# A change to a kernel

A Trainium2 kernel in raw Bass. Each change is traced through the code before it is run; then its result is given, and at the end why.

## The inputs

From the reference program:

~~~python
D_MODEL = 2048
BATCH = 1
SEQ = 512
DEPTH = 1
DEC_BATCH = 8
DEC_SEQ = 4
PAST_LEN = 1024
PAGE_SIZE = 128
N_HEADS = 8
HEAD_DIM = 128
ATTN_WIDTH = N_HEADS * HEAD_DIM
ROT_DIM = HEAD_DIM // 4
ROPE_THETA = 500000.0
IDX_HEADS = 16
IDX_DIM = 64
IDX_ROT_DIM = IDX_DIM // 4
TOPK_MAX = 256
Q_BLOCK = 128
POOL_WINDOWS = (2, 4, 8, 16)
N_POOL_GROUPS = len(POOL_WINDOWS)
POOL_WIDTH = D_MODEL - ATTN_WIDTH
POOL_GROUP_DIM = POOL_WIDTH // N_POOL_GROUPS
POOL_STATE = max(POOL_WINDOWS) - 1
MIX_WIDTH = ATTN_WIDTH + POOL_WIDTH
IN_SPLITS = (ATTN_WIDTH, ATTN_WIDTH, ATTN_WIDTH, ATTN_WIDTH,
             IDX_HEADS * IDX_DIM, IDX_DIM, IDX_HEADS, POOL_WIDTH, POOL_WIDTH)
IN_COLS = sum(IN_SPLITS)
DEEPNORM_ALPHA = (2 * DEPTH) ** 0.25
DEEPNORM_BETA = (8 * DEPTH) ** -0.25
LN_EPS = 1e-5
kernel_name = 'hybrid_dsa_pool_decode_step'
_drawn_inputs = setup_inputs
def setup_inputs(seed: int = 0) -> dict:
    key = jax.random.key(seed)
    ks = jax.random.split(key, 13)
    n_pages = PAST_LEN // PAGE_SIZE
    n_pool = (DEC_BATCH * n_pages * 5) // 4
    f32 = jnp.float32
    x_prompt = jax.random.normal(ks[0], (BATCH, SEQ, D_MODEL), f32)
    x_sample = jax.random.normal(ks[1], (DEC_BATCH, DEC_SEQ, D_MODEL), f32)
    cache_k = jax.random.normal(ks[2], (DEPTH, n_pool, PAGE_SIZE, N_HEADS, HEAD_DIM), f32)
    cache_v = jax.random.normal(ks[3], (DEPTH, n_pool, PAGE_SIZE, N_HEADS, HEAD_DIM), f32)
    cache_kidx = jax.random.normal(ks[4], (DEPTH, n_pool, PAGE_SIZE, IDX_DIM), f32)
    state_pool = jax.random.normal(ks[5], (DEPTH, DEC_BATCH, POOL_STATE, POOL_WIDTH), f32)
    page_table = jax.random.permutation(ks[6], n_pool)[:DEC_BATCH * n_pages].reshape(DEC_BATCH, n_pages).astype(jnp.int32)
    col_scale = np.ones((IN_COLS,), np.float32)
    col_scale[2 * ATTN_WIDTH:3 * ATTN_WIDTH] = DEEPNORM_BETA
    w_in = jax.random.normal(ks[7], (DEPTH, D_MODEL, IN_COLS), f32) * (D_MODEL ** -0.5) * jnp.asarray(col_scale)
    w_pool = jax.random.normal(ks[8], (DEPTH, N_POOL_GROUPS, POOL_GROUP_DIM, POOL_GROUP_DIM), f32) * (POOL_GROUP_DIM ** -0.5)
    pool_scale = 1.0 + 0.1 * jax.random.normal(ks[9], (DEPTH, POOL_WIDTH), f32)
    w_out = jax.random.normal(ks[10], (DEPTH, MIX_WIDTH, D_MODEL), f32) * (MIX_WIDTH ** -0.5) * DEEPNORM_BETA
    ln_g = 1.0 + 0.02 * jax.random.normal(ks[11], (DEPTH, D_MODEL), f32)
    ln_b = 0.02 * jax.random.normal(ks[12], (DEPTH, D_MODEL), f32)
    return {'x_prompt': x_prompt, 'x_sample': x_sample, 'cache_k': cache_k, 'cache_v': cache_v,
            'cache_kidx': cache_kidx, 'state_pool': state_pool, 'page_table': page_table,
            'w_in': w_in, 'w_pool': w_pool, 'pool_scale': pool_scale, 'w_out': w_out,
            'ln_g': ln_g, 'ln_b': ln_b}
def setup_inputs(seed=0):
    import zlib
    import numpy as np
    out = dict(_drawn_inputs(seed))
    spreads = {}
    factors = {'cache_k': 3.447,
     'cache_v': 2.674,
     'cache_kidx': 3.067,
     'pool_scale': 3.187,
     'ln_g': 2.904,
     'ln_b': 2.906}
    for name, (base, spread) in spreads.items():
        noise = np.random.default_rng([zlib.crc32(name.encode()), seed]).standard_normal(out[name].shape)
        drawn = base * np.exp(spread * noise) if base else spread * noise
        out[name] = __import__('jax').numpy.asarray(drawn.astype(out[name].dtype))
    for name, factor in factors.items():
        out[name] = (out[name] * factor).astype(out[name].dtype)
    return out
~~~

## The kernel

This version passes the check below. Parts that the changes do not touch are left out, as marked.

~~~python
from contextlib import ExitStack
import concourse.bass as bass
from concourse import mybir
ALU = mybir.AluOpType
ACT = mybir.ActivationFunctionType
AX = mybir.AxisListType
F32 = mybir.dt.float32
F32R = mybir.dt.float32r
BF16 = mybir.dt.bfloat16
I32 = mybir.dt.int32
P = 128
D = 2048
KC = D // P
NP_ = 512
NB = 8
NT = 4
NS = NB * NT
T = NP_ + NS
HT = T // 2
TT = NP_ // P
H = 8
IH = 16
ID = 64
PAGES = 8
PAST = PAGES * P
L = PAST + NS
TOPK_P = 128
TOPK_S = 256
ROUND = 8
# ... lines 30 to 39 left out
PICKED = -3e38
# ... lines 41 to 43 left out
TRI = [0, 128, 384, 768, 1280]
TILE_A, TILE_C, TILE_B, TILE_D = 1, 9, 41, 57
# ... lines 46 to 52 left out
        self.slot, self.full, self.free, self.read = slot, before + 1, before + 1, before + 2
def turn(n, slots, i=None, per=0):
    assert per % slots == 0
    return Turn(n % slots, n // slots if i is None else i * (per // slots) + n // slots)
# ... lines 57 to 59 left out
    def stage(self, names, banks, times=1):
        assert times == 1 or len(names) % len(banks) == 0, len(names)
        step = len(names) // len(banks)
        table = {name: (banks[k % len(banks)], self.used[banks[k % len(banks)]] + k // len(banks))
                 for k, name in enumerate(names)}
        assert len(table) == len(names)
        for k in range(len(names)):
            self.used[banks[k % len(banks)]] += times if times == 1 else 0
        for b in banks if times > 1 else ():
            self.used[b] += times * step
        def at(name, i=None, ago=0):
            b, n = table[name]
            return Turn(b, n if i is None else i * step + (n - ago * step))
        return at
class Steps:
    def __init__(self, eng, sem):
        self.eng, self.sem, self.done, self.i, self.per = eng, sem, 0, None, 0
    def value(self):
        return self.done if self.i is None else self.i * self.per + self.done
    def step(self, ins):
        ins.then_inc(self.sem, 1)
        self.done += 1
    def wait(self):
        self.eng.wait_ge(self.sem, self.value())
    def enter(self, i, per):
        self.i, self.per, self.start = i, per, self.done
    def leave(self, times):
        assert self.done - self.start == self.per, (self.done - self.start, self.per)
        self.done, self.i = self.start + times * self.per, None
def layer_program(nc, x_prompt, x_sample, cache_k, cache_v, cache_kidx, state_pool, page_table,
                  w_in, w_pool, pool_scale, w_out, ln_g, ln_b, square, idx_rot, head_rot, windows,
                  y_prompt, y_sample, p_k, p_v, p_kidx, p_pool, s_k, s_v, s_kidx, s_pool):
    ds = bass.ds
    ctx = ExitStack()
    with ctx:
        def sem(name):
            return ctx.enter_context(nc.semaphore(name))
        def sems(name, n):
            return [sem(f"{name}{j}") for j in range(n)]
        def sb(name, shape, dt=F32, where=ctx):
            return where.enter_context(nc.sbuf_tensor(name, shape, dt))
# ... lines 101 to 113 left out
        ident, causal, newmask = sq[:, 0:P], sq[:, P:2 * P], sq[0:NS, 256:288]
        pageT = sb("pageT", [1, NB * PAGES], I32)
        halfscale = sb("halfscale", [P, H])
        stat = sb("stat", [P, 32])
        outer = ExitStack()
        scoreS = sb("scoreS", [NS, L], F32, outer)
        scoreP = sb("scoreP", [P, TRI[4] - P], F32, outer)
# ... lines 121 to 123 left out
        top8 = sb("top8", [P, 3, 8], F32, outer)
        with ExitStack() as s:
            xnat = sb("xnat", [P, TT, D], F32, s)
            xnatS = sb("xnatS", [NS, D], F32, s)
        with ExitStack() as s:
# ... lines 129 to 131 left out
            wiB = sb("wiB", [P, IH, NS], F32, s)
            relu = sb("relu", [P, 2, 512], F32, s)
            kiPage = sb("kiPage", [P, NB * PAGES, ID], F32, s)
# ... lines 135 to 139 left out
            kiN = sb("kiN", [P, 5, ID], F32, s)
        with ExitStack() as s:
            qT = sb("qT", [P, 2, T], F32, s)
            kT = sb("kT", [P, 2, T], F32, s)
            vN = sb("vN", [P, 2, TT, P], F32, s)
            kN = sb("kN", [P, 5, P], F32, s)
            gate = sb("gate", [P, 2, T], F32, s)
            tanhC = sb("tanhC", [P, T], F32, s)
            prob = sb("prob", [P, TRI[4]], F32, s)
# ... lines 149 to 159 stand in the diff
            win = sb("win", [P, 2, UW], F32, s)
            pooledS = sb("pooledS", [P, 2, NS], F32, s)
            wp = sb("wp", [P, 2, 256], F32, s)
            hist = sb("hist", [NB * HIST, 2, P], F32, s)
# ... lines 164 to 169 stand in the diff
            bn = sb("bn", [P, 5, 4, 6], F32, s)
# ... lines 171 to 178 left out
        wiD = nc.dram_tensor("wiD", [IH, NS], F32, kind="Internal").ap()
# ... lines 180 to 182 left out
        stage_free = sems("stage_free", 2)
        tile_ready = sems("tile_ready", 2)
        acc_copied = sems("acc_copied", 2)
        bank_full = {j: sem(f"bank_full{j}") for j in four}
        bank_free = {j: sem(f"bank_free{j}") for j in four}
# ... lines 188 to 192 left out
        x_in = sems("x_in", TT)
# ... lines 194 to 197 left out
        wi_out = sem("wi_out")
        wi_back = sem("wi_back")
        qi_ready = sem("qi_ready")
# ... lines 201 to 203 left out
        kip_in = sem("kip_in")
# ... lines 205 to 208 left out
        prob_ready = sem("prob_ready")
        dve_steps = sem("dve_steps")
        kn_sent = sem("kn_sent")
        vn_sent = sems("vn_sent", 2)
        c_done = sem("c_done")
        drop_out = sem("drop_out")
# ... lines 215 to 221 stand in the diff
        exps_ready = sem("exps_ready")
        probS_ready = sem("probS_ready")
        hist_in = sems("hist_in", 2)
        wtab_in = sem("wtab_in")
# ... lines 226 to 236 left out
        kidx_sent = sem("kidx_sent")
        spool_sent = sem("spool_sent")
        y_sent = sem("y_sent")
        banks = Banks(four)
        xb = banks.stage([f"x{t}{q}" for t in range(TT + 1) for q in range(4)], four)
        ab = banks.stage(["wi"], four)
# ... lines 243 to 249 stand in the diff
            return [f"{u}{X}" for u in ("P0", "P1", "O0", "P2", "O1", "P3", "O2", "O3")]
        cb = banks.stage(["v0", "vs0", "v1", "vs1", "k0", "ks0", "S00", "S10", "S20", "S30", "k1", "ks1",
# ... lines 252 to 254 left out
        bb = banks.stage([*key_uses("a", 0, 9), "h0", *key_uses("a", 9, 13), "h1", *key_uses("a", 13, 16), "Sna", "u0",
# ... lines 256 to 259 left out
        def bank_wait(eng, b):
            eng.wait_ge(bank_full[b.slot], b.full)
            return bank[b.slot]
        def stand_alone(eng):
            eng.sem_inc(apart, 1)
# ... lines 265 to 268 left out
        def _(sp):
            def load_unit(view, half, col, t, width=P):
                if not (isinstance(t.free, int) and t.free == 1):
                    sp.wait_ge(stage_ready[t.slot], t.free - 1)
                    stand_alone(sp)
                sp.dma_start(rawW[:, t.slot, :, 0:width],
                             view[:, half * HU:(half + 1) * HU, ds(col, width)]).then_inc(w_landed[t.slot], 16)
# ... lines 276 to 290 stand in the diff
                sp.wait_ge(bank_free[b.slot], b.read)
            with sp.Fori(0, 4) as i:
                for n in range(4):
# ... lines 294 to 300 stand in the diff
            with sp.Fori(0, 3) as i:
                for j, (col, X) in enumerate(order):
                    load_tile(w_view, col + (2 * i + X) * P, TILE_C + 2 + j, i, 8)
            for j, (col, X) in enumerate(order[:6]):
# ... lines 305 to 313 stand in the diff
                    b = bb("m1s", g, ago=1)
                    sp.wait_ge(bank_full[b.slot], b.full)
                    stand_alone(sp)
                    sp.wait_ge(un_sent, 64 * g + 32)
                    for j in range(2):
# ... lines 319 to 341 stand in the diff
                    if tile < 4:
                        load_unit(w_view, half, GB0 + (2 * g + tile - 2) * P, t)
                    elif last:
                        load_unit(wo_view, half, (tile - 4) * P, t)
# ... lines 346 to 355 stand in the diff
                    for p in range(4):
# ... lines 357 to 369 stand in the diff
            for name in ("m1p", "m1s"):
                b = bb(name, GROUPS - 1)
                sp.wait_ge(bank_free[b.slot], b.read)
            sp.wait_ge(un_sent, 32 * (2 * GROUPS + 1))
            for t in range(TT):
                sp.dma_start(y[:, t, :], x_prompt[0, t * P:(t + 1) * P, :]).then_inc(y_in, 16)
# ... lines 376 to 409 left out
        def _(act):
            def high(tile, half, i=None, per=0, width=P):
                t = turn(2 * tile + half, 4, i, 2 * per)
                act.wait_ge(w_landed[t.slot], 16 * t.full)
                if half == 0:
                    act.wait_ge(stage_free[t.slot // 2], t.free)
                elif not (isinstance(t.free, int) and t.free == 1):
                    act.wait_ge(tile_ready[t.slot // 2], t.free - 1)
                act.activation(wH[:, t.slot, :, 0:width], rawW[:, t.slot, :, 0:width],
                               ACT.Copy).then_inc(high_ready[t.slot], 1)
# ... lines 420 to 424 left out
                return ap.rearrange("p (a t) -> p a t", a=2)
# ... lines 426 to 432 stand in the diff
            act.dma_start(halfscale[:], pool_scale[0].rearrange("(j p) -> p j", p=P), allow_slow_non_contiguous=True).then_inc(consts_in, 16)
# ... lines 434 to 450 left out
            act.activation(halves(kiT[0:ID, :]), src[0:ID], ACT.Copy).then_inc(copied, 1)
            high(2, 0)
            act.wait_ge(ki_ready, 1)
# ... lines 454 to 462 stand in the diff
                act.activation(relu[0:rows, t.slot, 0:n], src[0:rows, 0:n], ACT.Relu).then_inc(relu_full[t.slot], 1)
            with act.Fori(0, 4) as i:
                names = rt("r0") + rt("r1")
                for j in range(2):
                    high(TILE_A + j + 2, 0, i, 2)
                    for n in range(6 * j, 6 * j + 6):
                        before = rb(names[n - 2], i) if n >= 2 else rb(names[n + 10], i, ago=1)
                        rectify(rb(names[n], i), before, (int(names[n][-1]) + 1) * P, P, turn(n, 2, i, 12))
# ... lines 471 to 481 stand in the diff
                rectify(zb(name), behind[n], (int(name[-1]) + 1) * P, P, turn(RT + n, 2))
# ... lines 483 to 495 stand in the diff
                rectify(zb(f"R{n}"), behind[-3], 512, P, turn(RS + n, 2))
                if n + 2 < NB:
# ... lines 498 to 500 left out
            act.wait_ge(bank_free[b.slot], b.read)
            act.wait_ge(kidx_sent, 32)
            with act.Fori(0, 4) as i:
                def values(X):
                    b = cb(f"v{X}", i)
                    src = bank_wait(act, b)
                    act.wait_ge(vn_sent[X], 32 * i + 32)
                    out_of(b, vN[:, X, :, :].rearrange("p t d -> p (t d)"), src[:])
                    b2 = cb(f"vs{X}", i)
                    out_of(b2, vS[:, ds(2 * i + X, 1), :].rearrange("p a d -> p (a d)"), bank_wait(act, b2)[0:NS, 0:P])
                    act.wait_ge(bank_free[b.slot], b.read)
                    act.dma_start(p_v[0, 0, :, ds(2 * i + X, 1), :].rearrange("(t p) a d -> p t (a d)", p=P),
                                  vN[:, X, :, :]).then_inc(vn_sent[X], 16)
                    act.wait_ge(bank_free[b2.slot], b2.read)
                    act.dma_start(s_v[0, :, :, ds(2 * i + X, 1), :].rearrange("b t a d -> (b t) (a d)"),
                                  vS[:, ds(2 * i + X, 1), :].rearrange("p a d -> p (a d)")).then_inc(vn_sent[X], 16)
                def keys(X):
                    b, b2 = cb(f"k{X}", i), cb(f"ks{X}", i)
                    src = bank_wait(act, b)
# ... lines 520 to 525 stand in the diff
                    act.wait_ge(bank_free[b2.slot], b2.read)
                    act.dma_start(s_k[0, :, :, ds(2 * i + X, 1), :].rearrange("b t a d -> (b t) (a d)"),
# ... lines 528 to 530 left out
                def exps(X):
                    for t in range(TT):
                        b = cb(f"S{t}{X}", i)
                        act.wait_ge(bank_free[b.slot], b.read)
# ... lines 535 to 542 stand in the diff
                            bank_wait(act, cb(f"O{t - 2}{X}", i))
                        out_of(b, probT[:, t % 2, 0:t + 1, :].rearrange("p s t -> p (s t)"), src[:, 0:(t + 1) * P])
                for j in range(8):
# ... lines 546 to 550 left out
                        sample_part(gateS, 0, gate)
# ... lines 552 to 565 stand in the diff
                        exps(1)
                    src, copied = projected(TILE_C + j, i, 8)
                    if j in (2, 7):
                        act.activation(halves(tanhC[:]), src, ACT.Tanh, scale=0.5)
# ... lines 570 to 589 stand in the diff
                        b = bb(f"K{n}{'ab'[X]}", g)
                        out_of(b, kPT[:, 0, :, :].rearrange("p h k -> p (h k)"), bank_wait(act, b)[:])
# ... lines 592 to 598 left out
                def copy_tile(t):
                    src, copied = projected(TILE_B + t, g, 4)
                    if t < 2:
                        if t == 0:
                            bank_wait(act, bb("m1s", g, ago=1))
                        act.activation(U[:, t, HIST:HIST + HT], src[:, 0, :], ACT.Copy)
                        act.activation(U[:, t, HIST + HT:HIST + NP_], src[:, 1, 0:NP_ - HT], ACT.Copy)
                        act.activation(newU[:, t, :], src[:, 1, NP_ - HT:HT], ACT.Copy)
                        act.activation(sample_view(U[:, t], HIST, UE),
                                       src[:, 1, NP_ - HT:HT].rearrange("p (b r) -> p b r", b=NB),
                                       ACT.Copy).then_inc(copied, 1)
                    else:
                        if t == 3:
                            act.wait_ge(gate_ready, H + 2 * g + 1)
                        act.activation(halves(rot[:]), src, ACT.Tanh, scale=0.5)
                        act.activation(halves(raw[:, t - 2]), src, ACT.Copy).then_inc(copied, 1)
                def last_rows(t):
# ... lines 616 to 620 left out
                    act.wait_ge(bank_free[b.slot], b.read)
                    col = ds((2 * g + t) * P, P)
                    act.dma_start(p_pool[0, 0, :, col], uN[0:HIST, 0, :]).then_inc(un_sent, 16)
# ... lines 624 to 643 stand in the diff
                    src = bank_wait(act, b)
# ... lines 645 to 672 left out
            for t in range(TT + 1):
                n = P if t < TT else NS
                act.activation(y[0:n, t, :], y[0:n, t, :], ACT.Identity, bias=stat[0:n, 8 + t:9 + t],
# ... lines 676 to 682 stand in the diff
                pe.sem_inc(s, 2)
# ... lines 684 to 704 left out
            def take(b):
                pe.wait_ge(bank_free[b.slot], b.free)
                return bank[b.slot]
            def full(b, last):
                last.then_inc(bank_full[b.slot], 1)
# ... lines 710 to 738 left out
            def index_products(bank_of, names, slot):
                for name in names:
                    e, t = int(name[-2]), int(name[-1])
                    b = bank_of(name)
                    part = slice(ID * e, ID * e + ID)
                    full(b, pe.matmul(take(b)[:, 0:(t + 1) * P], raw[part, slot, t * P:(t + 1) * P],
                                      kiT[part, 0:(t + 1) * P], start=True, stop=True))
# ... lines 746 to 753 left out
            def pages_turned(n):
                b = zb(f"T{n}")
                dst = take(b)
                for a in range(PAGES // 2):
                    at = n * PAGES + 2 * a
                    last = pe.transpose(dst[:, a * P:(a + 1) * P], kiPage[:, at:at + 2, :].rearrange("p a d -> p (a d)"), ident)
                full(b, last)
# ... lines 761 to 768 stand in the diff
                last = pe.transpose(dst[:, t * ID:(t + 1) * ID], kiT[0:ID, t * P:(t + 1) * P], ident[0:ID, 0:ID])
# ... lines 770 to 775 stand in the diff
                b, b2 = zb(f"T{n}"), zb(f"R{n}")
                dst = take(b2)
                pe.wait_ge(bank_free[b.slot], b.read)
# ... lines 779 to 797 left out
            with pe.Fori(0, 4) as i:
# ... lines 799 to 806 left out
                def scores(X):
                    for t in range(TT):
# ... lines 809 to 840 stand in the diff
                        copied(TILE_C + j - 1, i, 8)
# ... lines 842 to 847 left out
                        scores(0)
# ... lines 849 to 861 stand in the diff
                def key_pages(X, beside):
                    def turned(n):
                        pair, hp = n // 4, n % 4
                        k = turn(4 * X + pair, 2, g, 8)
                        if hp == 0:
                            pe.wait_ge(k_in[k.slot], 32 * k.full)
                        b = bb(f"K{n}{'ab'[X]}", g)
                        dst = take(b)
# ... lines 870 to 876 stand in the diff
                        b, st = bb(f"K{n}{'ab'[X]}", g), b67(f"S{pair // 2}{'ab'[X]}", g)
                        pe.wait_ge(bank_free[b.slot], b.read)
# ... lines 879 to 882 left out
                        for e in range(2):
                            h = 2 * hp + e
# ... lines 885 to 892 stand in the diff
                    for n in range(16):
# ... lines 894 to 904 left out
                def probs_turned(X):
                    b = bb(f"Pt{'ab'[X]}", g)
                    dst = take(b)
                    pe.wait_ge(probS_ready, 2 * g + X + 1)
                    stand_alone(pe)
                    for p in range(PAGES):
                        pe.transpose(dst[:, p * NS:(p + 1) * NS], probS[:, p * P:(p + 1) * P], ident[0:NS, 0:NS])
                    full(b, pe.transpose(dst[0:NS, PAGES * NS:(PAGES + 1) * NS], probS[:, PAST:L], ident[0:NS, 0:NS]))
# ... lines 913 to 1009 left out
        def _(dve):
# ... lines 1011 to 1046 left out
            def add_head(b, before, t, r, h):
                sc = scoreP[:, TRI[t] - P:TRI[t + 1] - P]
# ... lines 1049 to 1073 left out
            for b in behind[-3:]:
                dve.wait_ge(bank_free[b.slot], b.read)
# ... lines 1076 to 1081 stand in the diff
                dve.wait_ge(relu_full[r.slot], r.full)
                cols = slice(n * NT, (n + 1) * NT)
                v = relu[:, r.slot, :].rearrange("p (g h t) -> p g h t", g=PAGES, h=IH)
                own.step(dve.tensor_tensor(v, v, wiB[:, :, cols].unsqueeze(1).to_broadcast([P, PAGES, IH, NT]), ALU.mult))
# ... lines 1086 to 1091 stand in the diff
            own.step(dve.tensor_tensor(v, v, wiB[0:NS], ALU.mult))
            own.wait()
# ... lines 1094 to 1102 left out
            dve.wait_ge(bank_free[b.slot], b.read)
            def pick(scores, top):
                own.wait()
                stand_alone(dve)
                own.step(dve.max(top, scores))
# ... lines 1108 to 1125 stand in the diff
            dve.wait_ge(consts_in, 32)
            own.step(dve.tensor_scalar(halfscale[:], halfscale[:], 0.5, None, ALU.mult))
            rounds = TOPK_S // ROUND // 4
            with dve.Fori(0, 4) as i:
# ... lines 1130 to 1133 left out
                def softmax(X):
                    for t in range(TT):
# ... lines 1136 to 1138 left out
                        dve.tensor_tensor_reduce(prob[:, TRI[t]:TRI[t + 1]], src[:, 0:(t + 1) * P],
                                                 keepP[:, TRI[t]:TRI[t + 1]], -SCALE, 3e38, ALU.add, ALU.min,
                                                 stat[:, t:t + 1]).then_inc(bank_free[b.slot], 1)
                    for t in range(TT):
                        dve.wait_ge(exp_ready, 8 * i + 4 * X + t + 1)
                        own.step(dve.reciprocal(stat[:, 16 + t:17 + t], stat[:, 8 + t:9 + t]))
# ... lines 1145 to 1152 stand in the diff
                                                 bank_wait(dve, b)[:, 0:P], 0.5, gate[:, X, cols],
                                                 ALU.mult, ALU.mult).then_inc(bank_free[b.slot], 1)
# ... lines 1155 to 1167 left out
                pick_keys(rounds - 6)
# ... lines 1169 to 1188 stand in the diff
                def queries(X):
                    dve.tensor_copy(qPad[:, X, :].rearrange("p (h c) -> p h c", h=H)[:, :, 0:NT],
                                    qS[:, :, ds((2 * g + X) * NT, NT)]).then_inc(pad_ready, 1)
# ... lines 1192 to 1196 left out
                def softmax(X):
# ... lines 1198 to 1204 left out
                    dve.wait_ge(bank_free[b.slot], b.read)
                    dve.tensor_reduce(stat[0:NS, 20:21], stat[0:NS, 16:19], AX.X, ALU.min).then_inc(max_ready, 1)
                    dve.wait_ge(exps_ready, 2 * g + X + 1)
                    own.step(dve.reciprocal(stat[0:NS, 22:23], stat[0:NS, 21:22]))
                    own.wait()
                    dve.tensor_scalar(probS[:], probS[:], stat[0:NS, 22:23], None, ALU.mult
# ... lines 1211 to 1216 stand in the diff
                        dst = win[:, lv % 2, :]
                        own.step(dve.scalar_tensor_tensor(dst[:, lo:UW], src[:, lo - w:UW - w], wtab[:, ds(g * WT + lv, 1)],
                                                          src[:, lo:UW], ALU.mult, ALU.add))
                        own.wait()
# ... lines 1221 to 1354 left out
~~~

## The check

Each version is built for the chip and then run in the instruction-level simulator with its race detector on. The run must end, and the outputs must be finite and agree with the reference within bounds. A version can fail by a data race, a semaphore race, a deadlock, NaN or inf, wrong values, a read of memory that it has not written, or a refusal by the build. The simulator fills memory that was never written with NaN and refuses most reads of bytes that still belong to an earlier tile. The race detector takes semaphore waits and drains, with what follows from them, as order. Queue order serves between TensorE's matmuls and transposes, except in the row-tile case below; on another engine it does not order a compute instruction's write after an earlier compute instruction's read, whatever the distance. It also counts as data races, when nothing orders them, two engines on one PSUM bank and 32-partition quadrant, reads included; two matmuls from different row tiles of one tiling mode into one bank and quadrant; and two Pool instructions in which different Q7 cores both read or both write the same 16 partitions, the cores being counted from each operand's start partition. A wait on an engine's compute instruction covers its earlier compute instructions. Most reads of SBUF or PSUM bytes last written under another tensor's name are refused, padding included.

## Change 1, to the kernel above

~~~diff
--- before.py
+++ after.py
@@ -149,11 +149,10 @@
             probT = sb("probT", [P, 2, TT, P], F32, s)
         outer.close()
         with ExitStack() as s:
-            kPage = sb("kPage", [P, 4, H, P], F32, s)
+            probS = sb("probS", [NS, L], F32, s)
             vPage = sb("vPage", [P, 4, H, P], F32, s)
             kPT = sb("kPT", [P, 2, 2, 2 * P], F32, s)
             qPad = sb("qPad", [P, 2, H * (NS + NT)], F32, s)
-            probS = sb("probS", [NS, L], F32, s)
             probST = sb("probST", [P, PAGES, NS], F32, s)
             probSTn = sb("probSTn", [NS, NS], F32, s)
             U = sb("U", [P, 2, UW], F32, s)
@@ -164,6 +163,7 @@
             uN = hist[0:NS]
             newU = sb("newU", [P, 2, NS], F32, s)
             wtab = sb("wtab", [P, GROUPS * WT], F32, s)
+            kPage = sb("kPage", [P, 2, 2, H, P], F32, s)
             outS = probS[0:NT, 0:H * P].rearrange("p (h d) -> p h d", h=H)
         with ExitStack() as s:
             y = sb("y", [P, 5, D], F32, s)
@@ -215,7 +215,6 @@
         mask_in = sems("mask_in", 2)
         pad_ready = sem("pad_ready")
         k_in = sems("k_in", 2)
-        k_free = sems("k_free", 2)
         v_in = sems("v_in", 4)
         v_free = sems("v_free", 4)
         max_ready = sem("max_ready")
@@ -243,7 +242,7 @@
         def rt(place):
             return [f"{place}{e}{t}" for e in range(2) for t in (1, 2, 3)]
         rb = banks.stage([*rt("r0"), *rt("r1")], four, 4)
-        zb = banks.stage(["T0", "T1", *rt("z"), "ki", "kis", *(u for n in range(NB) for u in (f"R{n}", f"T{n + 2}")
+        zb = banks.stage(["T0", "T1", "ki", "kis", *rt("z"), *(u for n in range(NB) for u in (f"R{n}", f"T{n + 2}")
                                                                if u not in ("T8", "T9"))], four)
         nb = banks.stage(["Rn", "S0", "S1", "Sn"], four)
         def c_uses(X):
@@ -276,15 +275,17 @@
             def load_tile(view, col, tile, i=None, per=0):
                 for half in range(2):
                     load_unit(view, half, col, turn(2 * tile + half, 4, i, 2 * per))
-            sp.dma_start(xnat[:, 0, :], x_prompt[0, 0:P, :]).then_inc(x_in[0], 16)
+            for t in range(2):
+                sp.dma_start(xnat[:, t, :], x_prompt[0, t * P:(t + 1) * P, :]).then_inc(x_in[t], 16)
             for half in range(2):
                 load_unit(w_view, half, KI0, turn(half, 4), KW)
             sp.dma_start(pageT[:], page_table.rearrange("(a b) c -> a (b c)", a=1)).then_inc(pages_in, 16)
             sp.dma_start(s_pool[0, :, 0:HIST - NT, :], state_pool[0, :, NT:HIST, :]).then_inc(spool_sent, 16)
             sp.wait_ge(pages_in, 16)
-            def load_page(cache, dst, index, done):
+            def page_number(cache, index):
                 stand_alone(sp)
-                page = sp.value_load(pageT[0:1, ds(index, 1)], min_val=0, max_val=cache.shape[0] - 1)
+                return sp.value_load(pageT[0:1, ds(index, 1)], min_val=0, max_val=cache.shape[0] - 1)
+            def load_page(cache, dst, page, done):
                 sp.dma_start(dst, cache[ds(page, 1)].rearrange("a p n -> p (a n)")).then_inc(done, 16)
             for q in range(4):
                 b = xb(f"x{TT}{q}")
@@ -294,7 +295,8 @@
                     load_unit(w_view, n % 2, QI0 + (2 * i + n // 2) * P, turn(2 * TILE_A + n, 4, i, 4))
                     for p in range(4):
                         at = 16 * i + (4 * n + p)
-                        load_page(cache_kidx[0], kiPage[:, ds(at, 1), :].rearrange("p a d -> p (a d)"), at, kip_in)
+                        load_page(cache_kidx[0], kiPage[:, ds(at, 1), :].rearrange("p a d -> p (a d)"),
+                                  page_number(cache_kidx[0], at), kip_in)
             for j in range(2):
                 load_tile(w_view, V0 + j * P, TILE_C + j)
             order = ((GA0, 0), (K0, 0), (Q0, 0), (K0, 1), (Q0, 1), (GA0, 1), (V0, 2), (V0, 3))
@@ -305,9 +307,24 @@
                 load_tile(w_view, col + (6 + X) * P, TILE_C + 26 + j)
             for j in range(2):
                 load_tile(w_view, U0 + j * P, TILE_B + j)
-            sp.wait_ge(c_done, 1)
             ck = cache_k[0].rearrange("n p h d -> n p (h d)")
             cv = cache_v[0].rearrange("n p h d -> n p (h d)")
+            def key_pages(g, X, pair):
+                t = turn(4 * X + pair, 2, g, 8)
+                pages = [page_number(ck, (2 * g + X) * PAGES + (2 * pair + e)) for e in range(2)]
+                if pair >= 2:
+                    b = bb(f"K{4 * pair - 5}{'ab'[X]}", g)
+                else:
+                    b = bb(f"K{4 * pair + 11}a", g) if X else bb(f"K{4 * pair + 11}b", g, ago=1)
+                sp.wait_ge(bank_full[b.slot], b.full)
+                for e in range(2):
+                    load_page(ck, kPage[:, 1 - t.slot, e, :, :].rearrange("p h d -> p (h d)"), pages[e], k_in[t.slot])
+            b = nb("Sn")
+            sp.wait_ge(bank_free[b.slot], b.read)
+            sp.wait_ge(kidx_sent, 32)
+            key_pages(0, 0, 0)
+            sp.wait_ge(c_done, 1)
+            key_pages(0, 0, 1)
             sp.dma_start(wtab[:], windows).then_inc(wtab_in, 16)
             def group(g, last):
                 def pool_loads():
@@ -319,23 +336,18 @@
                         sp.dma_start(hist[:, j, :], state_pool[0].rearrange("b r c -> (b r) c")[:, ds((2 * g + j) * P, P)]
                                      ).then_inc(hist_in[j], 16)
                     sp.dma_start(wp[:], w_pool[0, ds(g, 1)].rearrange("g (c p) d -> p (g c) d", p=P)).then_inc(wp_in, 16)
-                def key_pages(X, pair):
-                    t = turn(4 * X + pair, 2, g, 8)
-                    sp.wait_ge(k_free[t.slot], t.free)
-                    for e in range(2):
-                        load_page(ck, kPage[:, 2 * t.slot + e, :, :].rearrange("p h d -> p (h d)"),
-                                  (2 * g + X) * PAGES + 2 * pair + e, k_in[t.slot])
                 def mask(X):
                     b = bb("OTa", g) if X else bb("OTb", g, ago=1)
                     sp.wait_ge(bank_full[b.slot], b.full)
+                    sp.wait_ge(drop_out, 16)
                     stand_alone(sp)
                     sp.dma_start(probS[:], dropD[ds((2 * g + X) * NT, NT), :].unsqueeze(0).to_broadcast([H, NT, L])
                                  ).then_inc(mask_in[X], 16)
                 def value_page(X, p):
                     t = turn(8 * X + p, 4, g, 16)
+                    page = page_number(cv, (2 * g + X) * PAGES + p)
                     sp.wait_ge(v_free[t.slot], t.free)
-                    load_page(cv, vPage[:, t.slot, :, :].rearrange("p h d -> p (h d)"),
-                              (2 * g + X) * PAGES + p, v_in[t.slot])
+                    load_page(cv, vPage[:, t.slot, :, :].rearrange("p h d -> p (h d)"), page, v_in[t.slot])
                 def unit(j):
                     tile, half = 2 + j // 2, j % 2
                     t = turn(2 * (TILE_B + tile) + half, 4, g, 8)
@@ -346,10 +358,11 @@
                     else:
                         load_unit(w_view, half, U0 + (2 * g + 2 + tile - 4) * P, t)
                 for X in range(2):
-                    key_pages(X, 0)
-                    key_pages(X, 1)
-                    if not X:
+                    if X == 0:
                         pool_loads()
+                    else:
+                        key_pages(g, 1, 0)
+                        key_pages(g, 1, 1)
                     unit(4 * X)
                     if X:
                         unit(5)
@@ -357,13 +370,16 @@
                         value_page(X, p)
                     if not X:
                         unit(1)
-                    key_pages(X, 2)
+                    key_pages(g, X, 2)
                     unit(4 * X + 2)
-                    key_pages(X, 3)
+                    key_pages(g, X, 3)
                     mask(X)
                     unit(4 * X + 3)
                     for p in range(4, PAGES):
                         value_page(X, p)
+                if not last:
+                    for pair in range(2):
+                        key_pages(g + 1, 0, pair)
             with sp.Fori(0, GROUPS - 1) as g:
                 group(g, False)
             group(GROUPS - 1, True)
@@ -426,7 +442,7 @@
             def out_of(b, dst, src):
                 act.activation(dst, src, ACT.Copy).then_inc(bank_free[b.slot], 1)
             act.dma_start(sq[:], square).then_inc(square_in, 16)
-            for t in range(1, TT):
+            for t in range(2, TT):
                 act.dma_start(xnat[:, t, :], x_prompt[0, t * P:(t + 1) * P, :]).then_inc(x_in[t], 16)
             act.dma_start(xnatS[:], x_sample.rearrange("b t d -> (b t) d")).then_inc(xs_in, 16)
             act.dma_start(headrot[:], head_rot).then_inc(consts_in, 16)
@@ -454,9 +470,6 @@
             act.dma_start(kiT[ID:P, :], kiT[0:ID, :]).then_inc(ki_twice, 16)
             high(2, 1)
             act.dma_start(wiD, wiT[ID:KW, NP_:T]).then_inc(wi_out, 16)
-            act.wait_ge(wi_out, 16)
-            act.dma_start(wiB[:].rearrange("p h t -> p (h t)"),
-                          wiD.rearrange("h t -> (h t)").partition_broadcast(P)).then_inc(wi_back, 16)
             def rectify(b, before, n, rows, t):
                 src = bank_wait(act, b)
                 act.wait_ge(bank_free[before.slot], before.read)
@@ -471,11 +484,18 @@
                     src, copied = projected(TILE_A + j, i, 2)
                     act.activation(halves(raw[:, j]), src, ACT.Copy).then_inc(copied, 1)
                     high(TILE_A + j + 2, 1, i, 2)
+            act.wait_ge(wi_out, 16)
+            act.dma_start(wiB[:].rearrange("p h t -> p (h t)"),
+                          wiD.rearrange("h t -> (h t)").partition_broadcast(P)).then_inc(wi_back, 16)
             def pages_turned(n):
                 b = zb(f"T{n}")
                 out_of(b, kiPT[:, n % 2, :, :].rearrange("p a k -> p (a k)"), bank_wait(act, b)[:])
             for n in range(2):
                 pages_turned(n)
+            bk = zb("ki")
+            out_of(bk, kiN[:, 0:TT, :].rearrange("p a b -> p (a b)"), bank_wait(act, bk)[:, 0:TT * ID])
+            bks = zb("kis")
+            out_of(bks, kiN[0:NS, TT, :], bank_wait(act, bks)[0:NS, 0:ID])
             behind = [rb("r112", 3), rb("r113", 3)]
             for n, name in enumerate(rt("z")):
                 behind.append(zb(name))
@@ -483,13 +503,9 @@
             act.wait_ge(qis_near, 1)
             act.dma_start(qiS[ID:P, 1, 0:IH:2, :], qiN[0:ID]).then_inc(qis_far, 16)
             act.dma_start(qiS[0:ID, 0, 1:IH:2, :], qiN[ID:P]).then_inc(qis_far, 16)
-            b = zb("ki")
-            out_of(b, kiN[:, 0:TT, :].rearrange("p a b -> p (a b)"), bank_wait(act, b)[:, 0:TT * ID])
-            b2 = zb("kis")
-            out_of(b2, kiN[0:NS, TT, :], bank_wait(act, b2)[0:NS, 0:ID])
-            act.wait_ge(bank_free[b.slot], b.read)
+            act.wait_ge(bank_free[bk.slot], bk.read)
             act.dma_start(p_kidx[0, 0].rearrange("(t p) d -> p t d", p=P), kiN[:, 0:TT, :]).then_inc(kidx_sent, 16)
-            act.wait_ge(bank_free[b2.slot], b2.read)
+            act.wait_ge(bank_free[bks.slot], bks.read)
             act.dma_start(s_kidx[0].rearrange("b t d -> (b t) d"), kiN[0:NS, TT, :]).then_inc(kidx_sent, 16)
             for n in range(NB):
                 behind.append(zb(f"R{n}"))
@@ -520,6 +536,8 @@
                     act.wait_ge(kn_sent, 64 * i + 32 * X + 32)
                     out_of(b, kN[:, 0:TT, :].rearrange("p t d -> p (t d)"), src[:])
                     out_of(b2, kN[0:NS, TT, :], bank_wait(act, b2)[0:NS, 0:P])
+                def keys_out(X):
+                    b, b2 = cb(f"k{X}", i), cb(f"ks{X}", i)
                     act.wait_ge(bank_free[b.slot], b.read)
                     act.dma_start(p_k[0, 0, :, ds(2 * i + X, 1), :].rearrange("(t p) a d -> p t (a d)", p=P),
                                   kN[:, 0:TT, :]).then_inc(kn_sent, 16)
@@ -535,8 +553,8 @@
                         pr = prob[:, TRI[t]:TRI[t + 1]]
                         act.activation(pr, pr, ACT.Exp, bias=stat[:, t:t + 1], scale=-1.0,
                                        accum_out=stat[:, 8 + t:9 + t]).then_inc(exp_ready, 1)
-                def probs_turned(X):
-                    for t in range(TT):
+                def probs_turned(X, tiles=range(TT)):
+                    for t in tiles:
                         b = cb(f"P{t}{X}", i)
                         src = bank_wait(act, b)
                         if t >= 2:
@@ -552,14 +570,16 @@
                     if j == 4:
                         keys(0)
                         sample_part(kS, 0, kT)
+                        keys_out(0)
                     if j == 5:
                         act.wait_ge(head_ready, 4 * i + 3)
                         sample_part(qS, 0, qT)
                         exps(0)
                     if j == 6:
                         keys(1)
+                        probs_turned(0, (0, 1))
                         sample_part(kS, 1, kT)
-                        probs_turned(0)
+                        keys_out(1)
                     if j == 7:
                         act.wait_ge(head_ready, 4 * i + 5)
                         sample_part(qS, 1, qT)
@@ -570,20 +590,21 @@
                     dst = {0: raw[:, 0], 1: raw[:, 1], 2: raw[:, 0], 3: kT[:, 0], 4: qT[:, 0], 5: kT[:, 1],
                            6: qT[:, 1], 7: raw[:, 1]}[j]
                     act.activation(halves(dst), src, ACT.Copy).then_inc(copied, 1)
+                    if j == 6:
+                        probs_turned(0, (2, 3))
                     high(TILE_C + j + 2, 1, i, 8)
+                probs_turned(1)
                 act.wait_ge(gate_ready, 2 * i + 2)
                 sample_part(gateS, 1, gate)
-                probs_turned(1)
             for t in range(TT):
                 b = cb(f"O{t}1", 3)
                 act.wait_ge(bank_free[b.slot], b.read)
             act.wait_ge(kn_sent, 32 * (H + 1))
             for X in range(2):
                 act.wait_ge(vn_sent[X], 32 * (H // 2 + 1))
+            act.activation(stat[:, 30:31], halfscale[:, 0:1], ACT.Copy).then_inc(c_done, 1)
             act.wait_ge(drop_ready, 1)
             act.dma_start(dropD, scoreS[:]).then_inc(drop_out, 16)
-            act.wait_ge(drop_out, 16)
-            act.activation(stat[:, 30:31], halfscale[:, 0:1], ACT.Copy).then_inc(c_done, 1)
             with act.Fori(0, GROUPS) as g:
                 def keys_copied(X, lo, hi):
                     for n in range(lo, hi, 2):
@@ -624,20 +645,20 @@
                     act.dma_start(s_pool[0, :, HIST - NT:HIST, col], uN[:, 1, :]).then_inc(un_sent, 16)
                 for X in range(2):
                     keys_copied(X, 0, 9)
-                    high(TILE_B + 2 * X + 2, 0, g, 4)
                     if X == 0:
                         history(0)
                     else:
                         last_rows(1)
+                    high(TILE_B + 2 * X + 2, 0, g, 4)
                     keys_copied(X, 10, 13)
                     if X == 0:
                         history(1)
                     keys_copied(X, 14, 16)
-                    copy_tile(2 * X)
-                    high(TILE_B + 2 * X + 2, 1, g, 4)
                     act.wait_ge(max_ready, 2 * g + X + 1)
                     act.activation(probS[:], probS[:], ACT.Exp, bias=stat[0:NS, 20:21], scale=-1.0,
                                    accum_out=stat[0:NS, 21:22]).then_inc(exps_ready, 1)
+                    copy_tile(2 * X)
+                    high(TILE_B + 2 * X + 2, 1, g, 4)
                     if X == 0:
                         last_rows(0)
                     b = bb(f"Pt{'ab'[X]}", g)
@@ -676,7 +697,7 @@
                                scale=stat[0:n, t:t + 1]).then_inc(norm_ready, 1)
         @block.tensor
         def _(pe):
-            for s in (*stage_free, *acc_copied, *bank_free.values(), *k_free, *v_free):
+            for s in (*stage_free, *acc_copied, *bank_free.values(), *v_free):
                 pe.sem_inc(s, 1)
             pe.sem_inc(head_ready, 1)
             for s in (pooled_ready,):
@@ -761,8 +782,6 @@
             pe.wait_ge(kip_in, 16 * NB * PAGES)
             for n in range(2):
                 pages_turned(n)
-            pe.wait_ge(qi_ready, H + 1)
-            index_products(zb, rt("z"), 1)
             b = zb("ki")
             dst = take(b)
             for t in range(TT):
@@ -770,6 +789,8 @@
             full(b, last)
             b = zb("kis")
             full(b, pe.transpose(take(b)[0:NS, 0:ID], kiT[0:ID, NP_:T], ident[0:ID, 0:ID]))
+            pe.wait_ge(qi_ready, H + 1)
+            index_products(zb, rt("z"), 1)
             pe.wait_ge(qis_near, 1)
             pe.wait_ge(qis_far, 32)
             for n in range(NB):
@@ -809,32 +830,22 @@
                         b = cb(f"S{t}{X}", i)
                         full(b, pe.matmul(take(b)[:, 0:(t + 1) * P], qT[:, X, t * P:(t + 1) * P],
                                           kT[:, X, 0:(t + 1) * P], start=True, stop=True))
-                def attend(X):
-                    bv = cb(f"v{X}", i)
+                def turned(X, t):
+                    b = cb(f"P{t}{X}", i)
+                    dst = take(b)
+                    pe.wait_ge(prob_ready, 8 * i + 4 * X + t + 1)
+                    for s in range(t + 1):
+                        last = pe.transpose(dst[:, s * P:(s + 1) * P], prob[:, TRI[t] + s * P:TRI[t] + (s + 1) * P], ident)
+                    full(b, last)
+                def values_of(X, t):
+                    bv, bp, b = cb(f"v{X}", i), cb(f"P{t}{X}", i), cb(f"O{t}{X}", i)
+                    dst = take(b)
                     pe.wait_ge(bank_free[bv.slot], bv.read)
-                    def turned(t):
-                        b = cb(f"P{t}{X}", i)
-                        dst = take(b)
-                        pe.wait_ge(prob_ready, 8 * i + 4 * X + t + 1)
-                        for s in range(t + 1):
-                            last = pe.transpose(dst[:, s * P:(s + 1) * P], prob[:, TRI[t] + s * P:TRI[t] + (s + 1) * P], ident)
-                        full(b, last)
-                    def values_of(t):
-                        bp, b = cb(f"P{t}{X}", i), cb(f"O{t}{X}", i)
-                        dst = take(b)
-                        pe.wait_ge(bank_free[bp.slot], bp.read)
-                        for s in range(t + 1):
-                            last = pe.matmul(dst[:, 0:P], vN[:, X, s, :], probT[:, t % 2, s, :],
-                                             start=(s == 0), stop=(s == t))
-                        full(b, last)
-                    turned(0)
-                    turned(1)
-                    values_of(0)
-                    turned(2)
-                    values_of(1)
-                    turned(3)
-                    values_of(2)
-                    values_of(3)
+                    pe.wait_ge(bank_free[bp.slot], bp.read)
+                    for s in range(t + 1):
+                        last = pe.matmul(dst[:, 0:P], vN[:, X, s, :], probT[:, t % 2, s, :],
+                                         start=(s == 0), stop=(s == t))
+                    full(b, last)
                 for j in range(8):
                     unit(TILE_C + j, 0, i, 8)
                     if j in (1, 2):
@@ -849,13 +860,27 @@
                     if j == 6:
                         pe.wait_ge(head_ready, 4 * i + 4)
                         by_token("k", 1, kT[:, 1])
-                        attend(0)
+                        turned(0, 0)
+                        turned(0, 1)
                     if j == 7:
+                        values_of(0, 2)
+                        values_of(0, 3)
                         pe.wait_ge(head_ready, 4 * i + 5)
                         scores(1)
                     unit(TILE_C + j, 1, i, 8)
-                attend(1)
-            pe.wait_ge(c_done, 1)
+                    if j == 6:
+                        values_of(0, 0)
+                        turned(0, 2)
+                        values_of(0, 1)
+                        turned(0, 3)
+                turned(1, 0)
+                turned(1, 1)
+                values_of(1, 0)
+                turned(1, 2)
+                values_of(1, 1)
+                turned(1, 3)
+                values_of(1, 2)
+                values_of(1, 3)
             with pe.Fori(0, GROUPS) as g:
                 def quarter(X, n):
                     unit(TILE_B + 2 * X + n // 4, n // 2 % 2, g, 4, quarters=(n % 2,))
@@ -870,7 +895,7 @@
                         for e in range(2):
                             for a in range(2):
                                 last = pe.transpose(dst[:, (2 * e + a) * P:(2 * e + a + 1) * P],
-                                                    kPage[:, 2 * k.slot + a, 2 * hp + e, :], ident)
+                                                    kPage[:, 1 - k.slot, a, 2 * hp + e, :], ident)
                         full(b, last)
                     def products(n):
                         pair, hp = n // 4, n % 4
@@ -885,8 +910,6 @@
                             last = pe.matmul(bank[st.slot][0:NS, pair % 2 * 256:pair % 2 * 256 + 256],
                                              qPad[:, X, h * NS:(h + 1) * NS], kPT[:, n % 2, e, :],
                                              start=(h == 0), stop=(h == H - 1))
-                            if h == H - 2:
-                                last.then_inc(k_free[turn(4 * X + pair, 2).slot], 1)
                         if n % 8 == 7:
                             full(st, last)
                     turned(0)
@@ -1076,6 +1099,16 @@
             for t in (1, 2, 3):
                 at = TRI[t + 1] - 2 * P
                 own.step(dve.tensor_tensor(scoreP[:, at:at + P], scoreP[:, at:at + P], causal, ALU.add))
+            def pick_prompt():
+                tiles = [scoreP[:, TRI[t] - P:TRI[t + 1] - P] for t in (1, 2, 3)]
+                own.wait()
+                stand_alone(dve)
+                for n, sc in enumerate(tiles):
+                    own.step(dve.max(top8[:, n, :], sc))
+                own.wait()
+                stand_alone(dve)
+                for n, sc in enumerate(tiles):
+                    own.step(dve.match_replace(sc, top8[:, n, :], sc, PICKED))
             dve.wait_ge(wi_back, 16)
             for n in range(NB):
                 r, b = turn(RS + n, 2), zb(f"R{n}")
@@ -1086,6 +1119,7 @@
                 own.wait()
                 dve.tensor_reduce(scoreST[:, :, cols], v.rearrange("p g h t -> p g t h"), AX.X, ALU.add
                                   ).then_inc(bank_free[b.slot], 1)
+                pick_prompt()
             r = turn(RS + NB, 2)
             dve.wait_ge(relu_full[r.slot], r.full)
             v = relu[0:NS, r.slot, :].rearrange("p (h t) -> p h t", h=IH)
@@ -1108,18 +1142,10 @@
                 own.wait()
                 stand_alone(dve)
                 own.step(dve.match_replace(scores, top, scores, PICKED))
-            tiles = [scoreP[:, TRI[t] - P:TRI[t + 1] - P] for t in (1, 2, 3)]
-            with dve.Fori(0, TOPK_P // ROUND) as i:
+            with dve.Fori(0, TOPK_P // ROUND - NB) as i:
                 own.enter(i, 6)
-                own.wait()
-                stand_alone(dve)
-                for n, sc in enumerate(tiles):
-                    own.step(dve.max(top8[:, n, :], sc))
-                own.wait()
-                stand_alone(dve)
-                for n, sc in enumerate(tiles):
-                    own.step(dve.match_replace(sc, top8[:, n, :], sc, PICKED))
-                own.leave(TOPK_P // ROUND)
+                pick_prompt()
+                own.leave(TOPK_P // ROUND - NB)
             own.wait()
             own.step(dve.tensor_scalar(keepP[:, P:TRI[4]], scoreP[:], PICKED / 1.5, MASKED, ALU.is_gt, ALU.mult))
             own.step(dve.tensor_copy(keepP[:, 0:P], causal))
@@ -1145,8 +1171,8 @@
                         own.wait()
                         pr = prob[:, TRI[t]:TRI[t + 1]]
                         dve.tensor_scalar(pr, pr, stat[:, 16 + t:17 + t], None, ALU.mult).then_inc(prob_ready, 1)
-                def gated(X):
-                    for t in range(TT):
+                def gated(X, tiles):
+                    for t in tiles:
                         b = cb(f"O{t}{X}", i)
                         cols = slice(t * P, (t + 1) * P)
                         dve.scalar_tensor_tensor(mixed[:, ds(2 * i + X, 1), cols].rearrange("p a t -> p (a t)"),
@@ -1169,20 +1195,20 @@
                 softmax(0)
                 rotated(5, kT, 1)
                 dve.wait_ge(gate_ready, 2 * i + 1)
-                gated(0)
+                gated(0, (0, 1))
                 rotated(6, qT, 1)
+                gated(0, (2, 3))
                 softmax(1)
                 copied(TILE_C + 7, i, 8)
                 make_gate(1)
                 dve.wait_ge(gate_ready, 2 * i + 2)
-                gated(1)
+                gated(1, range(TT))
                 own.leave(4)
             own.wait()
             dve.tensor_scalar(scoreS[:], scoreS[:], PICKED / 1.5, MASKED, ALU.is_gt, ALU.mult).then_inc(drop_ready, 1)
             dve.wait_ge(c_done, 1)
             own.step(dve.memset(U[:, :, 0:HIST], 0.0))
             own.step(dve.memset(qPad[:], 0.0))
-            dve.wait_ge(wtab_in, 16)
             own.wait()
             with dve.Fori(0, GROUPS) as g:
                 own.enter(g, 2 * 6)
@@ -1211,6 +1237,7 @@
                                       ).then_inc(probS_ready, 1)
                 def pool_inputs(t):
                     copied(TILE_B + t, g, 4)
+                    dve.wait_ge(wtab_in, 16)
                     u, src = U[:, t, :], U[:, t, :]
                     for lv in range(4):
                         lo, w = (2 << lv) - 1, 1 << lv
~~~

### Trace

1. Hunks in order.
- SBUF: `probS` moves to the front of the group scope and `kPage` to the end, as `[P, 2, 2, H, P]`.
- `k_free` goes.
- `zb` puts `ki`, `kis` before `z`.
- SP: x tile 1 moves here. `page_number` is split from `load_page`. `key_pages` waits on `bank_full` of K uses, and pair 0 of group 0 is loaded before `c_done`. `mask` waits on `drop_out`. Next-group pairs 0 and 1 are loaded at the group end.
- ACT: the `wiB` load, `ki`/`kis`, `keys_out`, `probs_turned`, `c_done`, `high` and the exp all move.
- PE: `ki`/`kis` come first, `attend` is split, and `wait_ge(c_done, 1)` goes.
- DVE: `pick_prompt` goes into the R loop, `gated` is split, and the `wtab_in` wait moves.

2. Group scope bytes per partition. probS 4224, vPage 16384 (20608), kPT 4096 (24704), qPad 2304 (27008), probST 1024, probSTn 128 (28160). With UW about 679, U and win add 10864 (39024). pooledS 256, wp 2048, hist 1024 and newU 256 reach 42608, then wtab. Each kPage half is 8192, so half 1 starts at about 50800 plus wtab. The total is unchanged, since the tensors only trade places.

3. Does the early load hit live C data? `turn(0, 2)` gives slot 0, so the destination is `kPage[:, 1 - t.slot]`, half 1. C scope: qT, kT, gate 13056, vN 4096, kN 2560, tanhC 2176, prob 5120, probT 4096, in all 31104. It sits on outer: scoreS 4224, scoreP 4608, top8 96, and keepP if it is there. The end is near 45152 plus the rest of lines 121 to 123. About 5.6 KB plus wtab separates it from half 1. Those lines are left out, so the sum is not exact. Half 0 (from 42608) does meet C, and it is loaded only after `sp.wait_ge(c_done, 1)`.

4. Does half 1 meet index-phase data? `bank_free` of `nb("Sn")` at `b.read` puts the end of index-phase PSUM reading first, and `kidx_sent` at 32 covers both DMAs out of `kiN`. `kiPage` was transposed before.

5. Key slot reuse. Pair 2 overwrites pair 0 and waits for K3. Pair 3 waits for K7. X=1 pairs 0 and 1 wait for K11a and K15a. The next group waits for K11b and K15b through `ago=1`. Each K use's `full` is on its last transpose, and transposes are now the only readers of `kPage`. For g=0, `ago=1` asks a `bank_full` count that C and earlier stages reach without SP, whose C tiles and first TILE_B tiles are already queued. For the middle, `key_pages(g + 1, 0, pair)` inside group g=1 waits for K11b and K15b of g=1. The last group prefetches nothing. `k_in` rises by 32 per pair, and the load for the next turn follows PE's wait on the previous one. The PE index `1 - k.slot` matches SP.

6. `c_done` now precedes the drop copy. Who still touches scoreS? DVE writes it, then `drop_ready`, then ACT's DMA. In the group scope only probS lies on it (same 4224 bytes at the scope's start), and `mask` has `sp.wait_ge(drop_out, 16)`. The DMA fills all 32 rows and L columns under probS's name. vPage covers scoreP, keepP and some C data. `c_done` follows all four `O{t}1` reads of i=3, which are DVE's last gate uses and stand behind its last keepP uses. DVE waits for `c_done` only after its drop instruction, and ACT gives `c_done` before waiting on `drop_ready`: no cycle.

7. Without PE's `c_done` wait, its reads of kPage wait on `k_in`, of kPT on `bank_free`, of probS on `probS_ready`. kS and vS were written by ACT before the kPT copies PE waits for. wtab is read only after `dve.wait_ge(wtab_in, 16)`, a DMA issued after `c_done`.

8. zb banks: T0 0, T1 1, ki 2, kis 3, the six z uses 0,1,2,3,0,1, R0 2. From R0 on, the slots are as before, and PE and ACT follow the same order. `bk` and `bks` gate the DMAs. `wiB` is needed only after `dve.wait_ge(wi_back, 16)`, and ACT issues it after its loop, before z.

9. C order. Positions: k1 10, ks1 11, P0 12, P1 13, O0 14, P2 15, O1 16, P3 17, O2 18, O3 19, with S01 20 following on the new PE order. PE at j=6: P0, P1, second half, O0, P2, O1, P3; at j=7: O2, O3, scores(1). The order agrees with `c_uses`. Cycle question at j=6: ACT copies P0 and P1 before `projected`, so O0 and O1 can run. P2 and P3 are copied after `projected`, which needs only PE's second half. O2 needs bank 2 after O0, read by `gated(0, (0, 1))`, which stands before `rotated(6, ...)`. S21 needs O2 read by `gated(0, (2, 3))`, after rotated(6), which needs no scores(1). The j=6 order closes.

10. Overwrites. DVE rewrites prob in softmax(1) after S01's `bank_full`, behind all turned(0, t). probT slot 0 is rewritten for P2 after O0 is full, slot 1 after O1. kN is read by `keys_out` after the ACT copy's count, and the next keys wait on `kn_sent`. The last X=1 run: ACT turns all four, and DVE gets tanhC at j=7 before that, so O2's bank is freed independently of ACT's gate_ready wait.

11. Picking. There are 8 calls in the R loop plus `TOPK_P // ROUND - NB` = 8 in the Fori: 16 rounds, as before. Each has 3+3 steps, matching `enter(i, 6)`. `own.wait()` stands before both the max and the match_replace, so top8 and scoreP are ordered, including the causal adds.

12. Group ACT order: the exp now precedes `copy_tile(2X)` and `high(TILE_B+2X+2, 1)`. Does max_ready depend on either? `Sna` precedes `u0` in the bank order. SP's mask follows unit(4X+2), which reuses unit 4X+2 of tile 2X+1, staged earlier. DVE would close a cycle if it waited for that copy or high before softmax. Its call order is in lines left out, and nothing printed shows such a wait. The moved `high(.., 0)` behind history feeds tile 2X+2, while the K phase uses tile 2X.

13. SP registers: `page_number` keeps `stand_alone` before each `value_load`, and the bounds come from `shape[0]` of the same views. x_in[1] gets a single 16, now from SP. A register wait directly before a dynamic DMA is also what ACT does for `p_v`, and the operands are of the same kinds.

14. Weighing: no printed line yields a certain fault. The riskiest new access is the load into kPage half 1 during C. It is closed by `1 - t.slot` with the layout of step 3 and by the `nb("Sn")` and `kidx_sent` waits. Next comes the ACT reorder against the unseen DVE order, which would be a deadlock. The forecast is a pass.

Verdict before the run: it passes the check (chance of passing: 73 in 100).

### Result

The version passed the check.

## Why change 1 passed

A near version failed with a data race:

~~~text
RaceCondition: Single-core race (core 0)
WRITE(kPage) without proper synchronization with prior op WRITE(prob) which is DVE instruction #511, but this WRITE is only synchronized with DVE instructions through #503. The current op is SDMA packets on HWDGE queue of SP (qSPDynamicHW) engines 0,1,2,3,4,5,6,7,8,9,10,11,12,13,14,15 (#154 on engine 0).
[cut]
~~~

From that version to this one:

~~~diff
--- before.py
+++ after.py
@@ -164,5 +164,5 @@
             newU = sb("newU", [P, 2, NS], F32, s)
             wtab = sb("wtab", [P, GROUPS * WT], F32, s)
-            kPage = sb("kPage", [P, 4, H, P], F32, s)
+            kPage = sb("kPage", [P, 2, 2, H, P], F32, s)
             outS = probS[0:NT, 0:H * P].rearrange("p (h d) -> p h d", h=H)
         with ExitStack() as s:
@@ -319,11 +319,11 @@
                 sp.wait_ge(bank_full[b.slot], b.full)
                 for e in range(2):
-                    load_page(ck, kPage[:, 2 * t.slot + e, :, :].rearrange("p h d -> p (h d)"), pages[e], k_in[t.slot])
+                    load_page(ck, kPage[:, 1 - t.slot, e, :, :].rearrange("p h d -> p (h d)"), pages[e], k_in[t.slot])
             b = nb("Sn")
             sp.wait_ge(bank_free[b.slot], b.read)
             sp.wait_ge(kidx_sent, 32)
-            for pair in range(2):
-                key_pages(0, 0, pair)
+            key_pages(0, 0, 0)
             sp.wait_ge(c_done, 1)
+            key_pages(0, 0, 1)
             sp.dma_start(wtab[:], windows).then_inc(wtab_in, 16)
             def group(g, last):
@@ -896,5 +896,5 @@
                             for a in range(2):
                                 last = pe.transpose(dst[:, (2 * e + a) * P:(2 * e + a + 1) * P],
-                                                    kPage[:, 2 * k.slot + a, 2 * hp + e, :], ident)
+                                                    kPage[:, 1 - k.slot, a, 2 * hp + e, :], ident)
                         full(b, last)
                     def products(n):
~~~

The riskiest point is the key-page load issued before `c_done`, while the head loop may still use `prob`. Pair 0 of group 0 has `t.slot` 0, so `kPage[:, 1 - t.slot, e, :, :]` puts it in the upper half of `kPage`. Pair 1 goes to the lower half, and its load stands after `sp.wait_ge(c_done, 1)`. `c_done` follows ACT's waits on `bank_free` for the four `O{t}1` uses of the last trip. PE reads with the same mapping, `1 - k.slot`.

The near version wrote pair 0 through `2 * t.slot + e`, in the lower half, and issued both pairs before `c_done`. Its message names WRITE(kPage) from SP's queue against WRITE(prob), DVE instruction #511, with order only through #503. The version that passed loads the upper half just as early and draws no race, so it is the lower half that shares bytes with `prob`, and pair 0's load is the access named. The `bank_full` wait of `key_pages` and the waits on `nb("Sn")` and `kidx_sent` do not cover that write of `prob`.

The rule is the checker's, seen in the message: a DMA's write and an earlier DVE write to the same bytes need an order by waits or drains, with what follows from them. The pass shows that the upper half clears what is still in use, or is ordered after it. `kPage` now stands last in its scope.

On a chip. No chip run of this version is shown, and a pass in the simulator leaves that open.

The trace in hindsight. Step 3 decided it, with the waits of step 4: upper half early, lower half only after `c_done`.

Step 3 is false in "The end is near 45152" and "about 5.6 KB plus wtab". If tensors lie in printed order and UW is 679, the message's overlap puts the end of `prob` above 42608 plus wtab. `probT` adds 4096, so the C data ends above 46704 plus wtab. The gap to the upper half, at 50800 plus wtab, is under 4096 bytes.

Step 3 rested on the left-out outer tensors, step 9 on the left-out rest of the `cb` list, and step 12 on DVE's unseen call order. The pass settles the doubts of steps 3 and 12: no race and no deadlock in the simulator.

To carry over. When a load is moved ahead of the wait that ends a phase, work out which part of its buffer overlaps tensors that phase still uses, and check that the writer and the reader map the first load to the other part.
